# A change to a kernel

A Trainium2 kernel in Tile. Each change is traced through the code before it is run; then its result is given, and at the end why.

## The inputs

From the reference program:

~~~python
D_MODEL = 1024
BATCH = 1
SEQ = 256
DEPTH = 2
N_META = 16
BLOCK = 128
N_A_LAYERS = DEPTH // 2
N_B_LAYERS = DEPTH - N_A_LAYERS
CONV_WIDTH = 31
N_HEADS = 8
HEAD_DIM = D_MODEL // (2 * N_HEADS)
V_DIM = 2 * HEAD_DIM
ROT_DIM = HEAD_DIM // 4
ROPE_THETA = 500000.0
PEER_HEADS = 8
PEER_KEYS = 128
PEER_EXPERTS = PEER_KEYS * PEER_KEYS
PEER_HALF = 128
PEER_QDIM = 2 * PEER_HALF
PEER_TOPK = 16
PEER_CHUNK = 128
EPS = 1e-6
kernel_name = "yoco_conformer_diffattn_peer"
_drawn_inputs = setup_inputs
def setup_inputs(seed: int = 0) -> dict:
    key = jax.random.key(seed)
    ks = jax.random.split(key, 32)
    D = D_MODEL
    nrm = lambda k, shape, scale: jax.random.normal(k, shape, jnp.float32) * scale
    gain = lambda k, shape: 1.0 + 0.01 * jax.random.normal(k, shape, jnp.float32)
    return {
        "x": nrm(ks[0], (BATCH, SEQ, D), 1.0),
        "meta_tokens": nrm(ks[1], (N_META, D), 1.0),
        "a_norm_g": gain(ks[2], (N_A_LAYERS, D)),
        "a_pw1_w": nrm(ks[3], (N_A_LAYERS, D, 2 * D), D ** -0.5),
        "a_pw1_b": nrm(ks[4], (N_A_LAYERS, 2 * D), 0.01),
        "a_dw_w": nrm(ks[5], (N_A_LAYERS, CONV_WIDTH, D), CONV_WIDTH ** -0.5),
        "a_dw_b": nrm(ks[6], (N_A_LAYERS, D), 0.01),
        "a_ln_g": gain(ks[7], (N_A_LAYERS, D)),
        "a_ln_b": nrm(ks[8], (N_A_LAYERS, D), 0.01),
        "a_pw2_w": nrm(ks[9], (N_A_LAYERS, D, D), D ** -0.5),
        "a_pw2_b": nrm(ks[10], (N_A_LAYERS, D), 0.01),
        "kv_norm_g": gain(ks[11], (D,)),
        "w_kv": nrm(ks[12], (D, 2 * N_HEADS * HEAD_DIM + N_HEADS * V_DIM), D ** -0.5),
        "b_norm_g": gain(ks[13], (N_B_LAYERS, D)),
        "b_wq": nrm(ks[14], (N_B_LAYERS, D, 2 * N_HEADS * HEAD_DIM), D ** -0.5),
        "b_lambda_q1": nrm(ks[15], (N_B_LAYERS, HEAD_DIM), 0.1),
        "b_lambda_k1": nrm(ks[16], (N_B_LAYERS, HEAD_DIM), 0.1),
        "b_lambda_q2": nrm(ks[17], (N_B_LAYERS, HEAD_DIM), 0.1),
        "b_lambda_k2": nrm(ks[18], (N_B_LAYERS, HEAD_DIM), 0.1),
        "b_subln_g": gain(ks[19], (N_B_LAYERS, V_DIM)),
        "b_wo": nrm(ks[20], (N_B_LAYERS, N_HEADS * V_DIM, D), D ** -0.5),
        "f_norm_g": gain(ks[21], (DEPTH, D)),
        "f_wq": nrm(ks[22], (DEPTH, D, PEER_HEADS * PEER_QDIM), D ** -0.5),
        "f_subkey1": nrm(ks[23], (DEPTH, PEER_KEYS, PEER_HALF), PEER_HALF ** -0.5),
        "f_subkey2": nrm(ks[24], (DEPTH, PEER_KEYS, PEER_HALF), PEER_HALF ** -0.5),
        "f_u": nrm(ks[25], (DEPTH, PEER_EXPERTS, D), D ** -0.5),
        "f_v": nrm(ks[26], (DEPTH, PEER_EXPERTS, D), D ** -0.5),
        "final_norm_g": gain(ks[27], (D,)),
    }
def setup_inputs(seed=0):
    import zlib
    import numpy as np
    out = dict(_drawn_inputs(seed))
    spreads = {}
    factors = {'a_norm_g': 8.0,
     'a_pw1_b': 5.938,
     'a_dw_b': 2.875,
     'a_ln_g': 6.556,
     'a_ln_b': 6.433,
     'a_pw2_b': 3.569,
     'kv_norm_g': 8.0,
     'b_norm_g': 8.0,
     'b_lambda_k2': 4.131,
     'b_subln_g': 8.0,
     'f_norm_g': 8.0,
     'f_wq': 3.056,
     'f_subkey1': 3.121,
     'f_subkey2': 3.115,
     'f_u': 3.423,
     'f_v': 3.048,
     'final_norm_g': 6.238}
    for name, (base, spread) in spreads.items():
        noise = np.random.default_rng([zlib.crc32(name.encode()), seed]).standard_normal(out[name].shape)
        drawn = base * np.exp(spread * noise) if base else spread * noise
        out[name] = __import__('jax').numpy.asarray(drawn.astype(out[name].dtype))
    for name, factor in factors.items():
        out[name] = (out[name] * factor).astype(out[name].dtype)
    return out
~~~

## The kernel

This version passes the check below.

~~~python
import math
from contextlib import ExitStack
import numpy as np
import concourse.bass as bass
import concourse.tile as tile
from concourse import mybir
F32 = mybir.dt.float32
F32R = mybir.dt.float32r
I32 = mybir.dt.int32
U32 = mybir.dt.uint32
AF = mybir.ActivationFunctionType
ALU = mybir.AluOpType
AX = mybir.AxisListType
P = 128
D = 1024
ND = D // P
M = 16
N = 256
T = M + N
CW = 31
EPS = 1e-6
NEG = -3.0e38
LAM_INIT = 0.8 - 0.6 * math.exp(-0.3)
VECS = ["a_norm", "dw_b", "ln_g", "ln_b", "pw2_b", "kv_norm", "b_norm", "f_norm0", "f_norm1",
        "final_norm", "pw1_ba", "pw1_bg"]
VI = {n: i for i, n in enumerate(VECS)}
C_IDENT, C_IOTA, C_FOLD = 0, 128, 256
C_LOW = 272
C_MASK = C_LOW
C_ROPE = C_MASK + 128
CW_TOT = C_ROPE + 4 * T
PE_TAPS = [13] * 8
LAG = 3
GB = 8
QS = 2
S0 = 58
SE = 126
I0 = 104
def shape_consts():
    c = np.zeros((P, CW_TOT), np.float32)
    c[:, C_IDENT:C_IDENT + P] = np.eye(P, dtype=np.float32)
    c[:, C_IOTA:C_IOTA + P] = np.arange(P, dtype=np.float32)[None]
    for p in range(P):
        c[p, C_FOLD + p % M] = 1.0
    q = np.arange(P)
    c[:, C_MASK:C_MASK + P] = np.where(q[None, :] <= q[:, None], 3.0e38, NEG).astype(np.float32)
    inv = np.float32(500000.0) ** (-np.arange(0, 16, 2, dtype=np.float32) / np.float32(16))
    ang = (np.arange(T, dtype=np.float32)[:, None] * inv[None, :].astype(np.float32)).astype(np.float32)
    cos = np.cos(ang.astype(np.float64)).astype(np.float32)
    sin = np.sin(ang.astype(np.float64)).astype(np.float32)
    ct = np.ones((P, T), np.float32)
    st = np.zeros((P, T), np.float32)
    for comp in range(2):
        for half in range(2):
            b = comp * 64 + half * 8
            ct[b:b + 8] = cos.T
            st[b:b + 8] = sin.T if half else -sin.T
    c[:, C_ROPE:C_ROPE + T] = ct
    c[:, C_ROPE + T:C_ROPE + 2 * T] = st
    c[:, C_ROPE + 2 * T:C_ROPE + 3 * T] = ct * np.float32(0.125)
    c[:, C_ROPE + 3 * T:C_ROPE + 4 * T] = st * np.float32(0.125)
    return c
def build(tc, a, out_ap):
    nc = tc.nc
    V, S, PE, SY, GP = nc.vector, nc.scalar, nc.tensor, nc.sync, nc.gpsimd
    PSUM = bass.MemoryType.PSUM
    root = ExitStack()
    def pool(st, name, bufs, side="left", space=None):
        kw = dict(name=name, bufs=bufs)
        if space is not None:
            kw["space"] = space
        else:
            kw["side"] = side
        return st.enter_context(tc.tile_pool(**kw))
    cp = pool(root, "consts", 1)
    rawp = pool(root, "raw", 3)
    hlp = pool(root, "hl", 5)
    hT = cp.tile([P, ND, T], F32, name="hT")
    vec = cp.tile([P, len(VECS), ND], F32, name="vec")
    SY.dma_start(out=vec, in_=a["vecs"])
    cst = cp.tile([P, C_LOW], F32, name="cst")
    one1 = cp.tile([P, 1], F32, name="one1")
    V.memset(one1, 1.0)
    ones = one1.to_broadcast([P, P])
    ident = cst[:, C_IDENT:C_IDENT + P]
    iota = cst[:, C_IOTA:C_IOTA + P]
    fold = cst[:, C_FOLD:C_FOLD + M]
    def vcol(name, dt):
        return vec[:, VI[name], dt:dt + 1]
    def psum_pool(st, tag):
        return pool(st, "ps" + tag, 1, space=PSUM)
    class PS:
        def __init__(self, st, tag, mm=3, tr=1):
            self.p = psum_pool(st, tag)
            self.n_mm, self.n_tr = mm, tr
        def mm(self):
            return self.p.tile([P, 512], F32, name="mm", bufs=self.n_mm)
        def gg(self):
            return self.p.tile([P, 1024], F32, name="gg", bufs=2)
        def tr(self):
            return self.p.tile([P, 512], F32, name="tr", bufs=self.n_tr)
    H = ND // 2
    scrap = cp.tile([P, 1], F32, name="scrap")
    def preload(func):
        tc.keep_in_program_order(S.activation(scrap, one1, func))
    class Stream:
        def __init__(self, src, n):
            self.src, self.n, self.at, self.ready = src, n, 0, []
        def pull(self):
            raw = rawp.tile([P, ND, P], F32, name="raw")
            SY.dma_start(out=raw, in_=self.src(self.at))
            self.at += 1
            parts = []
            for k in range(2):
                hi = hlp.tile([P, H, P], F32R, name="hi")
                lo = hlp.tile([P, H, P], F32R, name="lo")
                r = raw[:, k * H:(k + 1) * H, :]
                S.activation(hi, r, AF.Copy)
                V.tensor_tensor(out=lo, in0=r, in1=hi.bitcast(F32), op=ALU.subtract)
                parts.append((hi, lo))
            self.ready.append(parts)
        def get(self):
            if not self.ready:
                self.pull()
            return self.ready.pop(0)
        def __iter__(self):
            for b in range(self.n):
                yield b, self.get()
    streams = {"pw1": Stream(lambda j: a["pw1"][j], 16), "pw2": Stream(lambda j: a["pw2"][j], 8),
               "kvq": Stream(lambda j: a["wkvq"][j], 24), "wo": Stream(lambda j: a["wo"][j], 8)}
    for layer in range(2):
        vv = a["fv"][layer].rearrange("(p i) (e c) -> p i e c", i=P, c=P)
        streams["q%d" % layer] = Stream(lambda j, l=layer: a["fwq"][l, j], 16)
        streams["u%d" % layer] = Stream(lambda j, l=layer: a["u"][l, j], P)
        streams["v%d" % layer] = Stream(lambda j, v=vv: v[:, j, :, :], P)
    SY.dma_start(out=hT[:, 0:2, :], in_=a["h0"][:, 0:2, :])
    streams["pw1"].pull()
    for d in range(2, ND, 2):
        SY.dma_start(out=hT[:, d:d + 2, :], in_=a["h0"][:, d:d + 2, :])
    SY.dma_start(out=cst, in_=a["cst"][:, 0:C_LOW])
    def mm24(out, parts, xh, xl, c0, n, halves=(0, 1)):
        for k in halves:
            hi, lo = parts[k]
            for w, x in ((hi, xh), (hi, xl), (lo, xh)):
                for j in range(H):
                    PE.matmul(out, lhsT=w[:, j, :], rhs=x[:, k * H + j, c0:c0 + n],
                              start=(k == 0 and w is hi and x is xh and j == 0),
                              stop=(k == 1 and w is lo and j == H - 1))
    def project_gen(ps, src, xh, xl, c0, ncol, cb):
        st_ = streams[src]
        for b in range(st_.at - len(st_.ready), st_.n):
            parts = st_.get()
            acc = ps.mm()
            mm24(acc[:, :ncol], parts, xh, xl, c0, ncol)
            cb(b, acc)
            yield b
    def project(*args):
        for _ in project_gen(*args):
            pass
    def rsqrt(wk, ps_ap, n, scale, tag="", then=None):
        v = wk.tile([P, n], F32, name="rs_v" + tag)
        s = wk.tile([P, n], F32, name="rs_s" + tag)
        r = wk.tile([P, n], F32, name="rs_r" + tag)
        V.tensor_scalar(out=v, in0=ps_ap, scalar1=scale, scalar2=EPS, op0=ALU.mult, op1=ALU.add)
        S.activation(s, v, AF.Sqrt)
        if then is not None:
            preload(then)
        V.reciprocal(out=r, in_=s)
        V.tensor_tensor(out=s, in0=r, in1=r, op=ALU.mult)
        V.scalar_tensor_tensor(out=s, in0=s, scalar=-0.5, in1=v, op0=ALU.mult, op1=ALU.mult)
        V.scalar_tensor_tensor(out=r, in0=s, scalar=1.5, in1=r, op0=ALU.add, op1=ALU.mult)
        return r
    def pair_squares(wk, src, n):
        out = []
        for d in range(0, ND, 2):
            s0 = wk.tile([P, n], F32, name="sqa", bufs=4)
            s1 = wk.tile([P, n], F32, name="sqb", bufs=2)
            S.activation(s0, src(d), AF.Square)
            S.activation(s1, src(d + 1), AF.Square)
            V.tensor_tensor(out=s0, in0=s0, in1=s1, op=ALU.add)
            out.append(s0)
        return out
    def tok_stat(wk, ps, sq, n, then=None):
        ch = [0, M, M + P] if n == T else [0, P]
        tp = ps.tr()
        for i, x in enumerate(sq):
            for j, c in enumerate(ch):
                PE.matmul(tp[:, j:j + 1], lhsT=x[:, c:c + P], rhs=one1, start=(i == 0 and j == 0),
                          stop=(i == len(sq) - 1), skip_group_check=True)
        return rsqrt(wk, tp[:, 0:len(ch)], len(ch), 1.0 / D, then=then)
    def spread(wk, ps, rt, n):
        ch = [(0, 0, M), (1, M, P), (2, M + P, P)] if n == T else [(0, 0, P), (1, P, P)]
        tp = ps.mm()
        for j, c, w in ch:
            PE.matmul(tp[:, c:c + w], lhsT=rt[0:w, j:j + 1].to_broadcast([w, P]), rhs=ident[0:w, 0:w],
                      start=True, stop=True)
        r = wk.tile([P, n], F32, name="rbc")
        S.activation(r, tp[:, 0:n], AF.Copy)
        return r
    def split_x(src, hi, lo):
        S.activation(hi, src, AF.Copy)
        V.tensor_tensor(out=lo, in0=src, in1=hi.bitcast(F32), op=ALU.subtract)
    def gain_split(gname, xh, xl, c0, n):
        for d in range(ND):
            S.activation(xh[:, d, :], hT[:, d, c0:c0 + n], AF.Copy, scale=vcol(gname, d))
            V.scalar_tensor_tensor(out=xl[:, d, :], in0=hT[:, d, c0:c0 + n], scalar=vcol(gname, d),
                                   in1=xh[:, d, :].bitcast(F32), op0=ALU.mult, op1=ALU.subtract)
    def rms_apply(wk, rstd, gname, xh, xl, c0, n, each=None):
        for d in range(ND):
            t = wk.tile([P, n], F32, name="xn", bufs=2)
            V.scalar_tensor_tensor(out=t, in0=hT[:, d, c0:c0 + n], scalar=vcol(gname, d), in1=rstd,
                                   op0=ALU.mult, op1=ALU.mult)
            split_x(t, xh[:, d, :], xl[:, d, :])
            if each is not None:
                each(d, t)
    def conv():
        st = ExitStack()
        ps = PS(st, "c")
        lp = pool(st, "cl", 1)
        dw = lp.tile([P, ND, CW], F32, name="dw")
        SY.dma_start(out=dw, in_=a["dw"])
        cc = lp.tile([P, ND, T], F32, name="cc")
        xh = lp.tile([P, ND, T], F32R, name="xh")
        xl = lp.tile([P, ND, T], F32R, name="xl")
        wk = pool(st, "cw", 1)
        gain_split("a_norm", xh, xl, 0, T)
        sqs = pair_squares(wk, lambda d: hT[:, d, :], T)
        stat = []
        up = pool(st, "cu", 3)
        dg = pool(st, "cd", 4)
        held = {}
        def cb(b, acc):
            i = b // 2
            if b == 0:
                stat.append(spread(wk, ps, tok_stat(wk, ps, sqs, T, then=AF.Sigmoid), T))
            rstd = stat[0]
            if b % 2 == 0:
                sg = up.tile([P, T], F32, name="sg")
                V.tensor_tensor(out=sg, in0=acc[:, :T], in1=rstd, op=ALU.mult)
                S.activation(sg, sg, AF.Sigmoid, bias=vcol("pw1_bg", i))
                held[i] = sg
                if i == ND - 1:
                    preload(AF.Sqrt)
                return
            u = up.tile([P, CW - 1 + T], F32, name="u", bufs=LAG + 2)
            V.memset(u[:, 0:CW - 1], 0.0)
            V.tensor_tensor(out=u[:, CW - 1:], in0=acc[:, :T], in1=rstd, op=ALU.mult)
            V.scalar_tensor_tensor(out=u[:, CW - 1:], in0=u[:, CW - 1:], scalar=vcol("pw1_ba", i),
                                   in1=held.pop(i), op0=ALU.add, op1=ALU.mult)
            us[i] = u
            if i >= LAG:
                tap_chain([i - LAG])
        def tap_chain(tiles):
            cps = {}
            for i in tiles:
                cps[i] = ps.gg()
                taps = PE_TAPS[i]
                for k in range(taps):
                    g = dg.tile([P, P], F32, name="dg")
                    S.activation(g, ident, AF.Copy, scale=dw[:, i, k:k + 1])
                    PE.matmul(cps[i][:, :T], lhsT=g, rhs=us[i][:, k:k + T], start=(k == 0), stop=(k == taps - 1))
            for k in range(CW):
                for i in tiles:
                    y = cc[:, i, :]
                    if k < PE_TAPS[i]:
                        continue
                    x = us[i][:, k:k + T]
                    if k == PE_TAPS[i]:
                        V.tensor_scalar(out=y, in0=x, scalar1=dw[:, i, k:k + 1], scalar2=vcol("dw_b", i),
                                        op0=ALU.mult, op1=ALU.add)
                    else:
                        V.scalar_tensor_tensor(out=y, in0=x, scalar=dw[:, i, k:k + 1], in1=y,
                                               op0=ALU.mult, op1=ALU.add)
            for i in tiles:
                V.tensor_tensor(out=cc[:, i, :], in0=cps[i][:, :T], in1=cc[:, i, :], op=ALU.add)
        us = {}
        project(ps, "pw1", xh, xl, 0, T, cb)
        for i in range(ND - LAG, ND - 2):
            tap_chain([i])
        tap_chain([ND - 2, ND - 1])
        streams["pw2"].pull()
        mean = ps.mm()
        for d in range(ND):
            PE.matmul(mean[:, :T], lhsT=ones, rhs=cc[:, d, :], start=(d == 0), stop=(d == ND - 1))
        mu = wk.tile([P, T], F32, name="mu")
        V.tensor_scalar(out=mu, in0=mean[:, :T], scalar1=1.0 / D, scalar2=None, op0=ALU.mult)
        def centred(d):
            V.tensor_tensor(out=cc[:, d, :], in0=cc[:, d, :], in1=mu, op=ALU.subtract)
            return cc[:, d, :]
        rs = spread(wk, ps, tok_stat(wk, ps, pair_squares(wk, centred, T), T, then=AF.Silu), T)
        yh = lp.tile([P, ND, T], F32R, name="yh")
        yl = lp.tile([P, ND, T], F32R, name="yl")
        for d in range(ND):
            t = wk.tile([P, T], F32, name="xn", bufs=2)
            V.tensor_tensor(out=t, in0=cc[:, d, :], in1=rs, op=ALU.mult)
            S.activation(t, t, AF.Silu, scale=vcol("ln_g", d), bias=vcol("ln_b", d))
            split_x(t, yh[:, d, :], yl[:, d, :])
        def cb2(b, acc):
            V.scalar_tensor_tensor(out=hT[:, b, :], in0=acc[:, :T], scalar=vcol("pw2_b", b),
                                   in1=hT[:, b, :], op0=ALU.add, op1=ALU.add)
        project(ps, "pw2", yh, yl, 0, T, cb2)
        streams["q0"].pull()
        st.close()
    def top16(src, vals, idx, scr):
        V.max(out=vals[:, 0:8], in_=src)
        V.max_index(out=idx[:, 0:8], in_max=vals[:, 0:8], in_values=src)
        V.match_replace(out=scr, in_to_replace=vals[:, 0:8], in_values=src, imm_value=NEG)
        V.max(out=vals[:, 8:16], in_=scr)
        V.max_index(out=idx[:, 8:16], in_max=vals[:, 8:16], in_values=scr)
    def peer(layer):
        meta = layer == 0
        ncol = T if meta else N
        c0 = T - ncol
        off = ncol - N
        gname = "f_norm%d" % layer
        st = ExitStack()
        stp = ExitStack()
        sts = ExitStack()
        ps = PS(stp, "p%d" % layer)
        act0 = pool(st, "act%d" % layer, 1).tile([P, I0, N], F32, name="act")
        if meta:
            mp = pool(st, "meta", 1, "right")
            xrep = mp.tile([P, D], F32, name="xrep")
            eidx = mp.tile([P, M], I32, name="eidx")
            mgate = mp.tile([P, M], F32, name="mgate")
            mdot = mp.tile([P, M], F32, name="mdot")
        w0 = pool(st, "w0%d" % layer, 1, "right")
        wh0 = w0.tile([P, 2, N], F32R, name="wh0")
        wl0 = w0.tile([P, 2, N], F32R, name="wl0")
        stq = ExitStack()
        qp = pool(stq, "hg%d" % layer, 1)
        gh = qp.tile([P, ND, ncol], F32R, name="gh")
        gl = qp.tile([P, ND, ncol], F32R, name="gl")
        xp = pool(sts, "xn%d" % layer, 1, "right")
        xh = xp.tile([P, ND, ncol], F32R, name="xh")
        xl = xp.tile([P, ND, ncol], F32R, name="xl")
        gp = pool(sts, "g%d" % layer, 1, "right")
        SL = gp.tile([P, 3, N], F32, name="SL")
        flat = act0.rearrange("p i t -> p (i t)")
        pos = [S0 * N]
        def shaped(ap, shape):
            if len(shape) == 1:
                return ap
            names = "abcd"[:len(shape)]
            return ap.rearrange("p (%s) -> p %s" % (" ".join(names), " ".join(names)),
                                **{n_: s_ for n_, s_ in zip(names, shape)})
        def carve(*shape):
            n = int(np.prod(shape))
            ap = flat[:, pos[0]:pos[0] + n]
            pos[0] += n
            assert pos[0] <= I0 * N
            return shaped(ap, shape)
        class Carver:
            def __init__(self):
                self.rings = {}
            def tile(self, shape, dt, name, bufs=1):
                r = self.rings.setdefault(name, [[], 0])
                if len(r[0]) < bufs:
                    r[0].append(carve(*shape[1:]))
                    return r[0][-1]
                r[1] += 1
                return r[0][(r[1] - 1) % bufs]
        wk = Carver()
        norm0 = pos[0]
        for _ in range(2):
            wk.tile([P, ncol], F32, name="xn", bufs=2)
        gain_split(gname, gh, gl, c0, ncol)
        acc0 = ps.mm()
        sqs = pair_squares(wk, lambda d: hT[:, d, c0:], ncol)
        mm24(acc0[:, :ncol], streams["q%d" % layer].get(), gh, gl, 0, ncol)
        rt = tok_stat(wk, ps, sqs, ncol)
        rstd = spread(wk, ps, rt, ncol)
        norm1 = pos[0]
        rtok = carve(2)
        xps = ps.gg() if meta else None
        def each(d, t):
            rep = wk.tile([P, 8, M], F32, name="rep", bufs=2)
            V.tensor_copy(rep, t[:, 0:M].unsqueeze(1).to_broadcast([P, 8, M]))
            PE.transpose(xps[:, d * P:(d + 1) * P], rep.rearrange("p a b -> p (a b)"), ident)
        def normalize():
            V.tensor_copy(rtok, rt[:, 1:3] if meta else rt[:, 0:2])
            rms_apply(wk, rstd, gname, xh, xl, c0, ncol, each if meta else None)
            if meta:
                S.activation(xrep[:, 0:512], xps[:, 0:512], AF.Copy)
                S.activation(xrep[:, 512:1024], xps[:, 512:1024], AF.Copy)
                rep = wk.tile([P, 8, M], F32, name="rep", bufs=2)[0:M]
                V.tensor_copy(rep, ident[0:M, 0:M].unsqueeze(1).to_broadcast([M, 8, M]))
                tp = ps.tr()
                PE.matmul(tp[:, 0:1], lhsT=rep.rearrange("p a b -> p (a b)"), rhs=rt[0:M, 0:1],
                          start=True, stop=True)
                V.tensor_copy(mrt, tp[:, 0:1])
        sk = carve(2, P)
        SY.dma_start(out=sk, in_=a["sk"][layer])
        vals = carve(2, 2, 8, M)
        idxu = carve(2, 2, 8, M).bitcast(U32)
        idxf = carve(2, 2, 8, M)
        ts = carve(2, 8, M)
        posu = carve(2, 8, M).bitcast(U32)
        if meta:
            mrt = carve(1)
            zz = carve(2, 8, P)
            GP.memset(zz, 0.0)
            mvals = carve(2, 1, M)
            midxu = carve(2, 1, M).bitcast(U32)
            midxf = carve(2, 1, M)
            mts = carve(1, M)
            mposu = carve(1, M).bitcast(U32)
        def cand_top(v1, v2, t_out, p_out):
            cand = wk.tile([P, M, M], F32, name="cand", bufs=2)
            scr = wk.tile([P, M * M], F32, name="scr2", bufs=2)
            V.tensor_tensor(out=cand, in0=v1.unsqueeze(2).to_broadcast([P, M, M]),
                            in1=v2.unsqueeze(1).to_broadcast([P, M, M]), op=ALU.add)
            top16(cand.rearrange("p a b -> p (a b)"), t_out, p_out, scr)
        tasks = []
        def cbq(b, acc):
            h, half = b // 2, b % 2
            q = wk.tile([P, ncol], F32, name="qsb", bufs=2)
            S.activation(q, acc[:, :ncol], AF.Copy)
            if meta:
                S.activation(zz[:, half, h, h * M:(h + 1) * M], acc[:, 0:M], AF.Copy)
            sc = ps.gg()
            for t in range(2):
                PE.matmul(sc[:, t * P:(t + 1) * P], lhsT=q[:, off + t * P:off + (t + 1) * P],
                          rhs=sk[:, half, :], start=True, stop=True)
            for t in range(2):
                scr = wk.tile([P, P], F32, name="scr", bufs=2)
                top16(sc[:, t * P:(t + 1) * P], vals[:, t, half, h, :], idxu[:, t, half, h, :], scr)
            if half == 1:
                for t in range(2):
                    tasks.append((2.0, lambda t=t, h=h: cand_top(vals[:, t, 0, h, :], vals[:, t, 1, h, :],
                                                                 ts[:, t, h, :], posu[:, t, h, :])))
        def resolve_half(half, nh, posu_, idxf_, ev, name):
            ns = nh * M
            if name == "d":
                assert norm1 - norm0 >= ns * M
                oh = shaped(flat[:, norm0:norm0 + ns * M], (ns, M))
            else:
                oh = wk.tile([P, ns, M], F32, name="oh" + name)
            oh4 = oh.rearrange("p (h k) r -> p h k r", h=nh)
            def first():
                ru = wk.tile([P, ns], F32, name="ru" + name, bufs=2).bitcast(U32)
                pu = posu_.rearrange("p a b -> p (a b)")
                if half == 0:
                    V.tensor_scalar(out=ru, in0=pu, scalar1=4, scalar2=None, op0=ALU.logical_shift_right)
                else:
                    V.tensor_scalar(out=ru, in0=pu, scalar1=15, scalar2=None, op0=ALU.bitwise_and)
                rf = wk.tile([P, ns], F32, name="rf" + name, bufs=2)
                V.tensor_copy(rf, ru)
                V.tensor_tensor(out=oh, in0=rf.unsqueeze(2).to_broadcast([P, ns, M]),
                                in1=iota[:, 0:M].unsqueeze(1).to_broadcast([P, ns, M]), op=ALU.is_equal)
            def second():
                V.tensor_tensor(out=oh4, in0=oh4,
                                in1=idxf_[:, half].unsqueeze(2).to_broadcast([P, nh, M, M]), op=ALU.mult)
            def third():
                V.tensor_reduce(out=ev, in_=oh, axis=AX.X, op=ALU.add)
            return [(2.5, first), (2.2, second), (2.2, third)]
        def gates(nh, ts_, dl, rt, name):
            V.tensor_tensor(out=dl, in0=ts_, in1=ts_[:, :, 0:1].to_broadcast([P, nh, M]), op=ALU.subtract)
            S.activation(dl, dl, AF.Exp, scale=rt)
            sm = wk.tile([P, nh], F32, name="sm" + name, bufs=2)
            V.tensor_reduce(out=sm, in_=dl, axis=AX.X, op=ALU.add)
            V.reciprocal(out=sm, in_=sm)
            V.tensor_tensor(out=dl, in0=dl, in1=sm.unsqueeze(2).to_broadcast([P, nh, M]), op=ALU.mult)
        def select_tasks():
            ev = carve(2, 3, 8 * M)
            dl = [ev[:, t, 2, :].rearrange("p (h k) -> p h k", h=8) for t in range(2)]
            def to_slots(t):
                tp = ps.tr()
                for i in range(3):
                    PE.transpose(tp[:, i * P:(i + 1) * P], ev[:, t, i, :], ident)
                S.activation(SL[:, :, t * P:(t + 1) * P],
                             tp[:, 0:3 * P].rearrange("p (i t) -> p i t", i=3), AF.Copy)
            r = [(0.4, lambda: V.tensor_copy(idxf, idxu))]
            for t in range(2):
                r.append((0.8, lambda t=t: gates(8, ts[:, t], dl[t], rtok[:, t:t + 1], "d")))
                for half in range(2):
                    r.extend(resolve_half(half, 8, posu[:, t], idxf[:, t], ev[:, t, half, :], "d"))
                r.append((0.1, lambda t=t: to_slots(t)))
            return r
        def meta_tasks():
            ev = carve(3, M)
            def lists(half):
                mps = ps.tr()
                for h in range(8):
                    PE.matmul(mps[:, 0:P], lhsT=zz[:, half, h, :], rhs=sk[:, half, :],
                              start=(h == 0), stop=(h == 7))
                scr = wk.tile([P, P], F32, name="scr", bufs=2)
                top16(mps[:, 0:P], mvals[:, half, 0, :], midxu[:, half, 0, :], scr)
            def cands():
                cand_top(mvals[:, 0, 0, :], mvals[:, 1, 0, :], mts[:, 0, :], mposu[:, 0, :])
                V.tensor_copy(midxf, midxu)
            def rest():
                gates(1, mts, mgate.unsqueeze(1), mrt, "m")
                for half in range(2):
                    for _, f in resolve_half(half, 1, mposu, midxf, ev[:, half, :], "m"):
                        f()
                V.scalar_tensor_tensor(out=ev[:, 2, :], in0=ev[:, 0, :], scalar=128.0, in1=ev[:, 1, :],
                                       op0=ALU.mult, op1=ALU.add)
                V.tensor_copy(eidx, ev[:, 2, :])
            return [(1.2, lambda: lists(0)), (1.2, lambda: lists(1)), (2.2, cands), (2.8, rest)]
        NB = N // GB
        due = [S0 + (i * (SE - S0)) // NB for i in range(NB)]
        acts = [act0]
        def pieces(lo, hi):
            r = []
            if lo < min(hi, I0):
                r.append((acts[0][:, lo:min(hi, I0)], lo, min(hi, I0)))
            if max(lo, I0) < hi:
                r.append((acts[1][:, max(lo, I0) - I0:hi - I0], max(lo, I0), hi))
            return r
        def gbatch(i, cur):
            t0 = i * GB
            gps = ps.gg()
            for s in range(GB // 4):
                A = gp.tile([P, 4, P], F32, name="A", bufs=2)
                B = gp.tile([P, 4, P], F32, name="B", bufs=2)
                ts0 = t0 + 4 * s
                io = iota.unsqueeze(1).to_broadcast([P, 4, P])
                V.tensor_tensor(out=A, in0=io, in1=SL[:, 0, ts0:ts0 + 4].unsqueeze(2).to_broadcast([P, 4, P]),
                                op=ALU.is_equal)
                V.tensor_tensor(out=B, in0=io, in1=SL[:, 1, ts0:ts0 + 4].unsqueeze(2).to_broadcast([P, 4, P]),
                                op=ALU.is_equal)
                for j in range(4):
                    S.activation(A[:, j, :], A[:, j, :], AF.Copy, scale=SL[:, 2, ts0 + j:ts0 + j + 1])
                for j in range(4):
                    c = (4 * s + j) * P
                    PE.matmul(gps[:, c:c + P], lhsT=A[:, j, :], rhs=B[:, j, :], start=True, stop=True)
            gv = gps.rearrange("p (t i) -> p i t", i=P)
            for ap, lo, hi in pieces(0, cur):
                sl = ap[:, :, t0:t0 + GB]
                V.tensor_tensor(out=sl, in0=gv[:, lo:hi, :], in1=sl, op=ALU.mult)
            for ap, lo, hi in pieces(cur, P):
                S.activation(ap[:, :, t0:t0 + GB], gv[:, lo:hi, :], AF.Copy)
        nxt = [0]
        credit = 0.0
        qgen = project_gen(ps, "q%d" % layer, gh, gl, 0, ncol, cbq)
        cbq(0, acc0)
        next(qgen)
        normalize()
        for _ in range(2):
            next(qgen)
        for b, parts in streams["u%d" % layer]:
            acc = ps.mm()
            mm24(acc[:, :N], parts, xh, xl, off, N)
            tau = nxt[0] * GB
            (slot, _, _), = pieces(b, b + 1)
            slot = slot[:, 0]
            if tau > 0:
                tmp = gp.tile([P, N], F32, name="ge")
                S.activation(tmp[:, 0:tau], acc[:, 0:tau], AF.Gelu)
                V.tensor_tensor(out=slot[:, 0:tau], in0=slot[:, 0:tau], in1=tmp[:, 0:tau], op=ALU.mult)
            if tau < N:
                S.activation(slot[:, tau:N], acc[:, tau:N], AF.Gelu)
            if b % QS == QS - 1 and b < 12 * QS:
                next(qgen)
                if b == 12 * QS - 1:
                    assert next(qgen, None) is None
                    stq.close()
                    acts.append(pool(st, "actb%d" % layer, 1).tile([P, P - I0, N], F32, name="actb"))
                    tasks.extend(select_tasks())
                    if meta:
                        tasks.extend(meta_tasks())
            credit = min(credit + 1.4, 3.0)
            while tasks and credit >= tasks[0][0]:
                credit -= tasks[0][0]
                tasks.pop(0)[1]()
            while nxt[0] < NB and due[nxt[0]] <= b:
                gbatch(nxt[0], b + 1)
                nxt[0] += 1
            if b == P - 2:
                streams["v%d" % layer].pull()
                split_x(acts[0][:, 0:2], wh0, wl0)
        assert nxt[0] == NB and not tasks
        sts.close()
        stp.close()
        stv = ExitStack()
        vps = pool(stv, "psv%d" % layer, 1, space=PSUM)
        banks = [vps.tile([P, 512], F32, name="o%d" % d) for d in range(ND)]
        accs = [banks[(d + 3) % ND] for d in range(ND)]
        wp = pool(stv, "w%d" % layer, 2, "right")
        if meta:
            rp = pool(stv, "rows", 3, "right")
            macc = rp.tile([P, D], F32, name="macc", bufs=1)
            urows = a["fu"]
            vrows = a["fv"][0]
        rows = {}
        def gather(k):
            r = rp.tile([P, D], F32, name="row")
            GP.indirect_dma_start(out=r, out_offset=None, in_=urows if k < M else vrows,
                                  in_offset=bass.IndirectOffsetOnAxis(ap=eidx[:, k % M:k % M + 1], axis=0))
            rows[k] = r
        def consume(k):
            r = rows.pop(k)
            if k < M:
                i = V.scalar_tensor_tensor(out=r, in0=r, scalar=1.0, in1=xrep, op0=ALU.mult, op1=ALU.mult,
                                           accum_out=mdot[:, k:k + 1])
                tc.keep_in_program_order(i)
                if k == M - 1:
                    S.activation(mdot, mdot, AF.Gelu)
                    preload(AF.Sqrt)
                    V.tensor_tensor(out=mgate, in0=mgate, in1=mdot, op=ALU.mult)
            elif k == M:
                V.tensor_scalar(out=macc, in0=r, scalar1=mgate[:, 0:1], scalar2=None, op0=ALU.mult)
            else:
                i = V.scalar_tensor_tensor(out=macc, in0=r, scalar=mgate[:, k - M:k - M + 1], in1=macc,
                                           op0=ALU.mult, op1=ALU.add)
                tc.keep_in_program_order(i)
        preload(AF.Sqrt)
        wh = wl = None
        for b, parts in streams["v%d" % layer]:
            k = b % 2
            if b == 0:
                wh, wl = wh0, wl0
            elif k == 0:
                wh = wp.tile([P, 2, N], F32R, name="wh")
                wl = wp.tile([P, 2, N], F32R, name="wl")
                (ap, _, _), = pieces(b, b + 2)
                split_x(ap, wh, wl)
            for d in range(ND):
                hi, lo = parts[d // H]
                for i, (w, x) in enumerate(((hi, wh), (hi, wl), (lo, wh))):
                    PE.matmul(accs[d][:, M:T], lhsT=w[:, d % H, :], rhs=x[:, k, :],
                              start=(b == 0 and i == 0), stop=(b == P - 1 and i == 2))
            if meta and b % 3 == 2:
                k = b // 3
                if 2 <= k < 2 * M + 2:
                    consume(k - 2)
                if k < 2 * M:
                    gather(k)
                if k == 2 * M + 3:
                    for d in range(ND):
                        PE.matmul(accs[d][:, 0:M], lhsT=macc[:, d * P:(d + 1) * P], rhs=fold,
                                  start=False, stop=False, skip_group_check=True)
        if layer == 0:
            streams["kvq"].pull()
        for d in range(ND):
            V.tensor_tensor(out=hT[:, d, c0:T], in0=accs[d][:, c0:T], in1=hT[:, d, c0:T], op=ALU.add)
        stv.close()
        st.close()
    def attention():
        st = ExitStack()
        ps = PS(st, "a", mm=2, tr=2)
        ps.gg()
        lp = pool(st, "al", 1)
        acst = lp.tile([P, CW_TOT - C_LOW], F32, name="acst")
        SY.dma_start(out=acst, in_=a["cst"][:, C_LOW:CW_TOT])
        mask = acst[:, C_MASK - C_LOW:C_MASK - C_LOW + P]
        rope = acst[:, C_ROPE - C_LOW:].rearrange("p (a t) -> p a t", a=4)
        lamv = lp.tile([64, 4], F32, name="lamv")
        SY.dma_start(out=lamv, in_=a["lam"])
        subg = lp.tile([P, 1], F32, name="subg")
        SY.dma_start(out=subg, in_=a["subg"])
        wk = pool(st, "aw", 2)
        xh = lp.tile([P, ND, T], F32R, name="kh")
        xl = lp.tile([P, ND, T], F32R, name="kl")
        bh = lp.tile([P, ND, N], F32R, name="bh")
        bl = lp.tile([P, ND, N], F32R, name="bl")
        gain_split("kv_norm", xh, xl, 0, T)
        acc0 = ps.mm()
        sqs = pair_squares(wk, lambda d: hT[:, d, :], T)
        mm24(acc0[:, :T], streams["kvq"].get(), xh, xl, 0, T)
        rtok = tok_stat(lp, ps, sqs, T)
        rstd = spread(lp, ps, rtok, T)
        for i in range(2):
            V.tensor_tensor(out=rope[:, i, :], in0=rope[:, i, :], in1=rstd, op=ALU.mult)
        for i in range(2, 4):
            V.tensor_tensor(out=rope[:, i, M:T], in0=rope[:, i, M:T], in1=rstd[:, M:T], op=ALU.mult)
        gain_split("b_norm", bh, bl, M, N)
        lpr = lp.tile([64, 2], F32, name="lpr")
        lv = lamv.rearrange("p (a b) -> p a b", b=2)
        V.tensor_tensor(out=lpr, in0=lv[:, :, 0], in1=lv[:, :, 1], op=ALU.mult)
        lps = ps.tr()
        PE.matmul(lps[:, 0:2], lhsT=one1[0:64, :].to_broadcast([64, P]), rhs=lpr, start=True, stop=True)
        lam = lp.tile([P, 2], F32, name="lamx")
        S.activation(lam, lps[:, 0:2], AF.Exp)
        V.scalar_tensor_tensor(out=lam[:, 0:1], in0=lam[:, 0:1], scalar=LAM_INIT, in1=lam[:, 1:2],
                               op0=ALU.add, op1=ALU.subtract)
        V.tensor_scalar(out=subg, in0=subg, scalar1=1.0 - LAM_INIT, scalar2=None, op0=ALU.mult)
        oh = lp.tile([P, 8, N], F32R, name="oh")
        ol = lp.tile([P, 8, N], F32R, name="ol")
        osb = lp.tile([P, 8, 2, P], F32, name="osb")
        ss = lp.tile([P, 8, 2], F32, name="ss")
        swap = list(range(8, 16)) + list(range(8)) + list(range(16, 32))
        def rotate(acc, n, ct, st_, out):
            t = wk.tile([P, n], F32, name="rt%d" % n)
            r = wk.tile([P, n], F32, name="rr%d" % n)
            V.stream_shuffle(out=t, in_=acc[:, :n], mask=swap)
            V.tensor_tensor(out=r, in0=acc[:, :n], in1=ct, op=ALU.mult)
            V.tensor_tensor(out=t, in0=t, in1=st_, op=ALU.mult)
            V.tensor_tensor(out=out, in0=r, in1=t, op=ALU.add)
        def values(acc, h):
            vt = wk.tile([P, T], F32, name="vt")
            S.activation(vt, acc[:, :T], AF.Copy)
            vc = [wk.tile([M, P], F32, name="vc0", bufs=3), wk.tile([P, P], F32, name="vc1", bufs=3),
                  wk.tile([P, P], F32, name="vc2", bufs=3)]
            tp = ps.tr()
            PE.transpose(tp[:, 0:P], vt[:, M:M + P], ident)
            PE.transpose(tp[:, P:2 * P], vt[:, M + P:T], ident)
            PE.transpose(tp[0:M, 2 * P:3 * P], vt[:, 0:M], ident)
            S.activation(vc[1], tp[:, 0:P], AF.Copy, scale=rtok[:, 1:2])
            S.activation(vc[2], tp[:, P:2 * P], AF.Copy, scale=rtok[:, 2:3])
            S.activation(vc[0], tp[0:M, 2 * P:3 * P], AF.Copy, scale=rtok[0:M, 0:1])
            return vc
        def attend(h, kT, qT):
            ats = []
            for t in range(2):
                nk = M + (t + 1) * P
                sc = ps.gg()
                e = wk.tile([P, 2, T], F32, name="e%d" % t)
                sm = wk.tile([P, 2], F32, name="sm%d" % t)
                mx = wk.tile([P, 2], F32, name="mx%d" % t)
                scv = sc.rearrange("p (c n) -> p c n", c=2)
                for c in range(2):
                    PE.matmul(scv[:, c, 0:nk], lhsT=qT[c * 64:(c + 1) * 64, t * P:(t + 1) * P],
                              rhs=kT[c * 64:(c + 1) * 64, 0:nk], start=True, stop=True)
                dg = scv[:, :, nk - P:nk]
                V.tensor_tensor(out=dg, in0=dg, in1=mask.unsqueeze(1).to_broadcast([P, 2, P]), op=ALU.min)
                V.tensor_reduce(out=mx, in_=scv[:, :, 0:nk], axis=AX.X, op=ALU.max)
                V.tensor_scalar(out=mx, in0=mx, scalar1=-1.0, scalar2=None, op0=ALU.mult)
                for c in range(2):
                    S.activation(e[:, c, 0:nk], scv[:, c, 0:nk], AF.Exp, bias=mx[:, c:c + 1],
                                 accum_out=sm[:, c:c + 1])
                V.reciprocal(out=sm, in_=sm)
                V.tensor_tensor(out=sm[:, 1:2], in0=sm[:, 1:2], in1=lam[:, 0:1], op=ALU.mult)
                V.tensor_scalar(out=e[:, 1, 0:nk], in0=e[:, 1, 0:nk], scalar1=sm[:, 1:2], scalar2=None,
                                op0=ALU.mult)
                V.scalar_tensor_tensor(out=e[:, 0, 0:nk], in0=e[:, 0, 0:nk], scalar=sm[:, 0:1],
                                       in1=e[:, 1, 0:nk], op0=ALU.mult, op1=ALU.subtract)
                tp = ps.tr()
                at = wk.tile([P, 3, P], F32, name="at%d" % t)
                for i in range(t + 1):
                    PE.transpose(tp[:, i * P:(i + 1) * P], e[:, 0, M + i * P:M + (i + 1) * P], ident)
                PE.transpose(tp[0:M, 2 * P:3 * P], e[:, 0, 0:M], ident)
                S.activation(at[:, 0:t + 1, :], tp[:, 0:(t + 1) * P].rearrange("p (i q) -> p i q", q=P), AF.Copy)
                S.activation(at[0:M, 2, :], tp[0:M, 2 * P:3 * P], AF.Copy)
                ats.append(at)
            return ats
        def mix(h, ats, vc):
            for t, at in enumerate(ats):
                po = ps.tr()
                for i in range(t + 1):
                    PE.matmul(po[:, 0:P], lhsT=at[:, i, :], rhs=vc[1 + i], start=(i == 0), stop=False)
                PE.matmul(po[:, 0:P], lhsT=at[0:M, 2, :], rhs=vc[0], start=False, stop=True)
                S.activation(osb[:, h, t, :], po[:, 0:P], AF.Copy)
                sq = wk.tile([P, P], F32, name="osq")
                S.activation(sq, po[:, 0:P], AF.Square, accum_out=ss[:, h, t:t + 1])
        def subln(h0, n):
            r = rsqrt(wk, ss[:, h0:h0 + n, :].rearrange("p a b -> p (a b)"), 2 * n, 1.0 / P, tag="o")
            for h in range(h0, h0 + n):
                tp = ps.tr()
                for t in range(2):
                    j = 2 * (h - h0) + t
                    V.tensor_scalar(out=osb[:, h, t, :], in0=osb[:, h, t, :], scalar1=r[:, j:j + 1], scalar2=None,
                                    op0=ALU.mult)
                    PE.transpose(tp[:, t * P:(t + 1) * P], osb[:, h, t, :], ident)
                S.activation(oh[:, h, :], tp[:, 0:N], AF.Copy, scale=subg)
                V.scalar_tensor_tensor(out=ol[:, h, :], in0=tp[:, 0:N], scalar=subg,
                                       in1=oh[:, h, :].bitcast(F32), op0=ALU.mult, op1=ALU.subtract)
        for b in range(24):
            h, kind = b // 3, b % 3
            if b == 0:
                acc = acc0
            else:
                parts = streams["kvq"].get()
                acc = ps.mm()
                if kind == 1:
                    mm24(acc[:, :N], parts, bh, bl, 0, N)
                else:
                    mm24(acc[:, :T], parts, xh, xl, 0, T)
            if kind == 0:
                kT = wk.tile([P, T], F32, name="kT", bufs=3)
                rotate(acc, T, rope[:, 0, :], rope[:, 1, :], kT)
            elif kind == 1:
                qT = wk.tile([P, N], F32, name="qT", bufs=3)
                rotate(acc, N, rope[:, 2, M:T], rope[:, 3, M:T], qT)
                ats = attend(h, kT, qT)
            else:
                vc = values(acc, h)
                if h == 7:
                    preload(AF.Sqrt)
                mix(h, ats, vc)
                if h == 4:
                    subln(0, 4)
        early = []
        for b in range(2):
            parts = streams["wo"].get()
            acc = ps.mm()
            mm24(acc[:, :N], parts, oh, ol, 0, N, (0,))
            early.append((acc, parts))
        subln(4, 4)
        def cbo(b, acc):
            V.tensor_tensor(out=hT[:, b, M:T], in0=acc[:, :N], in1=hT[:, b, M:T], op=ALU.add)
        for b, (acc, parts) in enumerate(early):
            mm24(acc[:, :N], parts, oh, ol, 0, N, (1,))
            cbo(b, acc)
        project(ps, "wo", oh, ol, 0, N, cbo)
        streams["q1"].pull()
        st.close()
    def final():
        st = ExitStack()
        ps = PS(st, "f")
        wk = pool(st, "fw", 1)
        res = wk.tile([P, ND, N], F32, name="res")
        rstd = spread(wk, ps, tok_stat(wk, ps, pair_squares(wk, lambda d: hT[:, d, M:], N), N), N)
        for d in range(ND):
            V.scalar_tensor_tensor(out=res[:, d, :], in0=hT[:, d, M:T], scalar=vcol("final_norm", d),
                                   in1=rstd, op0=ALU.mult, op1=ALU.mult)
            if d % 2 == 1:
                SY.dma_start(out=out_ap[:, d - 1:d + 1, :], in_=res[:, d - 1:d + 1, :])
        st.close()
    conv()
    peer(0)
    attention()
    peer(1)
    final()
    root.close()
def pack_blocks(w):
    return w.reshape(ND, P, -1, P).transpose(2, 1, 0, 3)
def pcols(v):
    return v.reshape(-1, P).T
def pack_inputs(i):
    i = {k: np.asarray(v) for k, v in i.items()}
    h0 = np.concatenate([i["meta_tokens"], i["x"][0]], axis=0).T.reshape(ND, P, T).transpose(1, 0, 2)
    b1 = i["a_pw1_b"][0]
    vecs = [i["a_norm_g"][0], i["a_dw_b"][0], i["a_ln_g"][0], i["a_ln_b"][0], i["a_pw2_b"][0],
            i["kv_norm_g"], i["b_norm_g"][0], i["f_norm_g"][0], i["f_norm_g"][1], i["final_norm_g"],
            b1[:D], b1[D:]]
    pw1 = i["a_pw1_w"][0]
    pw1 = np.stack([pw1[:, D:].reshape(D, ND, P), pw1[:, :D].reshape(D, ND, P)], axis=2).reshape(D, 2 * D)
    wkv = i["w_kv"]
    u = i["f_u"].reshape(2, P, P, ND, P).transpose(0, 2, 4, 3, 1)
    sk = np.stack([i["f_subkey1"], i["f_subkey2"]], axis=1).transpose(0, 3, 1, 2)
    r = {
        "cst": shape_consts(),
        "h0": h0,
        "vecs": np.stack([pcols(v) for v in vecs], axis=1),
        "dw": i["a_dw_w"][0].reshape(CW, ND, P).transpose(2, 1, 0),
        "pw1": pack_blocks(pw1),
        "pw2": pack_blocks(i["a_pw2_w"][0]),
        "wkvq": np.stack([pack_blocks(wkv[:, :D]), pack_blocks(i["b_wq"][0]), pack_blocks(wkv[:, D:])],
                         axis=1).reshape(3 * ND, P, ND, P),
        "wo": pack_blocks(i["b_wo"][0]),
        "fwq": np.stack([pack_blocks(i["f_wq"][l]) for l in range(2)]),
        "sk": sk,
        "u": u,
        "fu": i["f_u"][0],
        "fv": i["f_v"],
        "lam": np.stack([i["b_lambda_q1"][0], i["b_lambda_k1"][0], i["b_lambda_q2"][0],
                         i["b_lambda_k2"][0]], axis=1),
        "subg": i["b_subln_g"][0].reshape(P, 1),
    }
    return {k: np.ascontiguousarray(v) for k, v in r.items()}
def kernel(**inputs):
    import concourse.bacc as bacc
    from concourse.bass_utils import run_bass_kernel_spmd
    arrays = pack_inputs(inputs)
    nc = bacc.Bacc("TRN2", target_bir_lowering=False, num_devices=1)
    a = {n: nc.dram_tensor("in_" + n, v.shape, mybir.dt.from_np(v.dtype), kind="ExternalInput").ap()
         for n, v in arrays.items()}
    out = nc.dram_tensor("out_0_dram", (P, ND, N), F32, kind="ExternalOutput").ap()
    with tile.TileContext(nc) as tc:
        build(tc, a, out)
    r = run_bass_kernel_spmd(nc, [{"in_" + n: v for n, v in arrays.items()}], core_ids=[0])
    got = r.results[0]["out_0_dram"]
    return np.ascontiguousarray(got.transpose(2, 1, 0).reshape(1, N, D))
~~~

## The check

Each version is built for the chip and then run in the instruction-level simulator with its race detector on. The run must end, and the outputs must be finite and agree with the reference within bounds. A version can fail by a data race, a semaphore race, a deadlock, NaN or inf, wrong values, a read of memory that it has not written, or a refusal by the build. The simulator fills memory that was never written with NaN and refuses most reads of bytes that still belong to an earlier tile. Tile gives a tile its slot at its first write; tiles of one tag take their slots in the order in which the code first writes them, while other ready work may be reordered; a deadlock over slots is found when the kernel is built.

## Change 1, to the kernel above

~~~diff
--- before.py
+++ after.py
@@ -32,7 +32,7 @@
 PE_TAPS = [13] * 8
 LAG = 3
 GB = 8
-QS = 2
+QS = 3
 S0 = 58
 SE = 126
 I0 = 104
~~~

### Trace

1. The diff has one hunk.
 - `QS = 2` becomes `QS = 3`. It touches `b % QS == QS - 1 and b < 12 * QS` and `b == 12 * QS - 1` in `peer`. So it moves the `next(qgen)` calls, `stq.close()`, the `actb` allocation and the `tasks.extend` calls. No shape, tag, bank or semaphore is named.

2. Does the q generator still run out exactly? `pull` and `get` have consumed block 0, so `project_gen` covers blocks 1..15. One `next` comes before `normalize()` and two after it, giving blocks 1..3. The loop now fires at b=2, 5, ..., 35. Block 4 is at b=2, block 13 at b=29 and block 15 at b=35, which makes 12 calls. `assert next(qgen, None) is None` at b=35 holds.

3. Is `actb` allocated in time? `acts[1]` is first touched when b reaches I0=104, and it is appended at b=35. `stq.close()` comes after the last q matmul on `gh`/`gl`. Closed. Its size does not change.

4. Where does the scratch live? `pos = [S0 * N]` starts at act slot 58. For layer 0 with ncol=272, the region from `norm0` holds two `xn` (544 floats), four `sqa` and two `sqb` (1632), three `rs_*` of 3 (9) and `rbc` (272). The total is 2457 floats, so `norm1 - norm0 >= ns * M` (2048) holds. `oh` for name "d" is `flat[:, norm0:norm0 + ns * M]`, which is slots 58 to 65. In layer 1 the region is 512+1536+6+256 = 2310 floats and `oh` starts at slot 58 too. So every "d" resolve must finish before b=58 writes slot 58.

5. Work the credit by hand. Block 13's two cand tasks run at b=29 and b=30, and credit is back at 3.0 before b=35. At b=35 block 15 adds two cand tasks (2.0 each), followed by the select list.
 - b=35: 3.0, cand, leaves 1.0. b=36: 2.4, cand, leaves just under 0.4. b=37: index copy (0.4) and gates t=0 (0.8), leaves 0.6.
 - b=39: capped at 3.0, `first` of half 0, leaves 0.5. b=41: `second`, leaves 0.8. At b=42 the sum is 2.2 less one rounding step, so `third` waits for b=43.
 - Half 1 runs at b=45, 47 and 49, with `to_slots(0)` at b=49, leaving 0.7.
 - t=1: gates b=50, `first` b=51, `second` b=53, `third` b=55. Half 1 `first` is at b=57, leaving 0.5.
 - b=58: 1.9, nothing. b=59: `second`. b=60: nothing. b=61: `third` and `to_slots(1)`.

6. Does the rounding decide it? If every 2.2 comparison succeeded on equality, half 1 of t=1 would run `first` at b=55, `second` at b=57 and `third` at b=58. The credit loop comes after `S.activation(slot[:, tau:N], acc[:, tau:N], AF.Gelu)` in the same trip, so `third` would still read an overwritten slot 58. The fault does not hang on the rounding.

7. Follow the overlap. At b=58, `tau` is 0 and Gelu overwrites slot 58, which is the first 256 floats of `oh`: entries 0..15, head 0. At b=59, slot 59 (head 1) is overwritten. Then `second` multiplies `oh4` in place by `idxf`. This turns act slots 58 and 59 into Gelu values times key indices, and nothing rewrites those first activations. At b=60 and 61, slots 60 and 61 are overwritten before `third` sums them. Heads 0..3 of tokens 128..255 therefore get non-integer second indices in `ev`, and `is_equal` against `iota` in `gbatch` mostly gives a zero row in B. Those experts drop out.

8. Could it be a race or an unwritten read instead? All of these APs are views of the one tile `act0`, so program order is tracked between ScalarE and VectorE. The bytes were written, under the same tile. The values are finite, so NaN is not indicated.

9. Does `SL` arrive late for `gbatch`? `due[0]` is 58 and needs tokens 0..7, written at b=49. Token 128 belongs to batch 16, with due 58 + 16*68//32 = 92, after b=61. Closed by `due`.

10. Meta tasks: lists at b=62 and 63, cands at b=64, rest at b=66. `sk` starts 2459 floats in, in slot 67, and the lists and `mvals` lie above it. These end before their slots are taken.

11. The fault is the same in both layers and on every schedule, because it sits in program order: resolve scratch and live activations share slots 58..65 after b=58. It corrupts rows 58 and 59 and drops routed experts for half of the tokens, with no earlier build or ordering fault found. The forecast is finite but wrong output.

Verdict before the run: it gives wrong values (chance of passing: 3 in 100).

### Result

The version produced NaN or inf.

~~~text
NonfiniteError: act_1669 has 76 nonfinite elements, 0.115966796875%
~~~

## Trying a fix

`act_1669` has 76 nonfinite elements; the share implies 65536, the size of a two-slot read such as `split_x(ap, wh, wl)`. Tasks outlive b=57. From b=58 `gbatch` stores gates into columns `t0:t0+GB` of all slots above `b`, where scratch lives; step 10 considered only slot turns. `lists` at b=62 and 63 and `cands` at b=64 then let `match_replace` write `NEG`, -3.0e38, over stored gates. Where Gelu exceeds about 1.13, `slot[:, 0:tau]` times Gelu likely overflows. `oh` is also hit, as step 7 found. `QS = 3` ends the queue at b=35 instead of 23, so pacing of 1.4 runs to b=66. This repair empties `tasks` before b=58; moving `S0` by eight slots would overrun the scratch, so the pace is raised.

~~~diff
--- before.py
+++ after.py
@@ -561,5 +561,5 @@
                     if meta:
                         tasks.extend(meta_tasks())
-            credit = min(credit + 1.4, 3.0)
+            credit = min(credit + 2.2, 3.0)
             while tasks and credit >= tasks[0][0]:
                 credit -= tasks[0][0]
~~~

With 2.2 a trip, the t=0 gates run at b=37, its slots at b=43, the t=1 gates at b=44 and its slots at b=50. Meta work follows at b=51, 52, 53 and 54, where credit is 3.0 against 2.8. Layer 1 ends at b=50. Both precede slot 58 and the first `gbatch`. No tile or space total changes; the remaining risk is an unseen second fault in the new interleaving, which data dependencies should order. Chance of passing: 93 in 100.

The patched version passed the check.

The pass bears out that emptying `tasks` before b=58 removes the fault; no chip run was made. The patch cures it and keeps `QS = 3`, giving up the even spread of routing work. The higher rate could start only after b=35. "`lists` at b=62 and 63 and `cands` at b=64" is too wide: only `lists(1)`, b=63, puts `NEG` over stored gates. No run tested the overflow path alone.

## Why change 1 failed

The rule comes from the code: with this layout every carved scratch task must finish before the first `gbatch` in trip b=58, and the "d" resolves, whose `oh` starts in slot 58, before that trip. In that trip Gelu takes slot 58 before the tasks run, and then the first `gbatch`, through `for ap, lo, hi in pieces(cur, P)`, stores live gate columns in every later act slot. Before the change the queue began 12 trips earlier, which left room at the rate of 1.4.

The `NEG` values of `lists(0)` and `cands` miss the columns already stored. The `scr` of `lists(1)` occupies floats 7340 to 7467 of the carve, so its tail is slot 87, columns 0 to 43, and later batches rewrite the columns from 24 up. A chip would be harmed: the overwrites are in program order and the overflow is fp32 arithmetic.

The trace in hindsight. Step 10 failed: "These end before their slots are taken". It assumed that a slot is taken only at its own trip. Step 3 made the same mistake: `acts[1]` is first touched at b=58, by `pieces(cur, P)`, not at b=104. Its conclusion stands, because `actb` is allocated at b=35. Step 9 visited `gbatch` but checked only whether `SL` was ready.

Step 8 dismissed NaN because it took the values to be finite. It did not ask what values late tasks leave behind.

Step 7's `oh` overlap is real, but its account is incomplete: gate columns also land in slots 59 to 65 at b=58. The patched version has neither fault: by the arithmetic of its credit, its tasks end at b=54 in layer 0 and b=50 in layer 1. Step 11's finite output was wrong, and its "rows 58 and 59" was too narrow: `second` at b=59 also scales the gate columns in slots 60 to 65, and the meta scratch extends to slot 99. Its "the same in both layers" does not hold for the `NEG` path either, because `meta_tasks` runs only in layer 0.

To carry over. When a schedule change delays work in scratch carved from a live buffer, find the first write of any column into any later slot, not just the slot's own trip. Then ask what sentinel values such as `NEG` late tasks leave for arithmetic that follows.
